# Differential-attention value sums, sub-layer RMS norm and write-out in group_a, moved to a query-on-partitions layout

A Trainium2 kernel in Tile, reviewed for correctness before it was run.

## The reference

~~~python
import math
import jax, jax.numpy as jnp
from jax import lax
import numpy as np
D_MODEL = 1024
BATCH = 1
SEQ = 2048
DEPTH = 1
CHUNK = 64
QBLOCK = 128
HEAD_DIM = 64
MIX_WIDTH = D_MODEL
A_HEADS = 4
A_WIDTH = A_HEADS * 2 * HEAD_DIM
B_HEADS = 8
B_WIDTH = B_HEADS * HEAD_DIM
IN_WIDTH = 6 * 512
D_FF = ((8 * D_MODEL // 3 + 255) // 256) * 256
PLE_DIM = 256
ROPE_THETA = 10000.0
LN_EPS = 1e-5
DEEPNORM_ALPHA = (2.0 * DEPTH) ** 0.25
DEEPNORM_BETA = (8.0 * DEPTH) ** -0.25
kernel_name = "hymba_diff_stickbreak_deepnorm_encoder"
def layer_norm(x, g, b):
    xf = x.astype(jnp.float32)
    mu = jnp.mean(xf, axis=-1, keepdims=True)
    var = jnp.mean(jnp.square(xf - mu), axis=-1, keepdims=True)
    y = (xf - mu) * lax.rsqrt(var + LN_EPS)
    return (y * g.astype(jnp.float32) + b.astype(jnp.float32)).astype(x.dtype)
def rms_norm(x, g):
    xf = x.astype(jnp.float32)
    y = xf * lax.rsqrt(jnp.mean(jnp.square(xf), axis=-1, keepdims=True) + LN_EPS)
    return y * g.astype(jnp.float32)
def rope_tables(seq_len):
    inv_freq = 1.0 / (ROPE_THETA ** (jnp.arange(0, HEAD_DIM, 2, dtype=jnp.float32) / HEAD_DIM))
    ang = jnp.arange(seq_len, dtype=jnp.float32)[:, None] * inv_freq[None, :]
    ang = jnp.concatenate([ang, ang], axis=-1)
    return jnp.cos(ang), jnp.sin(ang)
def apply_rope(t, cos, sin):
    tf = t.astype(jnp.float32)
    t1, t2 = jnp.split(tf, 2, axis=-1)
    rot = jnp.concatenate([-t2, t1], axis=-1)
    return tf * cos[None, :, None, :] + rot * sin[None, :, None, :]
def differential_attention(q, k, v, lam):
    S = q.shape[1]
    scale = 1.0 / math.sqrt(HEAD_DIM)
    vf = v.astype(jnp.float32)
    outs = []
    for blk in range(S // QBLOCK):
        t0, t1 = blk * QBLOCK, (blk + 1) * QBLOCK
        qpos = jnp.arange(t0, t1)
        kpos = jnp.arange(t1)
        mask = (qpos[:, None] // CHUNK) >= (kpos[None, :] // CHUNK)
        s = jnp.einsum('bqhmd,bkhmd->bhmqk', q[:, t0:t1], k[:, :t1]) * scale
        s = jnp.where(mask[None, None, None], s, -jnp.inf)
        pr = jax.nn.softmax(s, axis=-1)
        w = pr[:, :, 0] - lam * pr[:, :, 1]
        outs.append(jnp.einsum('bhqk,bkhe->bqhe', w, vf[:, :t1]))
    return jnp.concatenate(outs, axis=1)
def stick_breaking_attention(q, k, v):
    S = q.shape[1]
    scale = 1.0 / math.sqrt(HEAD_DIM)
    qf, kf, vf = q.astype(jnp.float32), k.astype(jnp.float32), v.astype(jnp.float32)
    outs = []
    for blk in range(S // QBLOCK):
        t0, t1 = blk * QBLOCK, (blk + 1) * QBLOCK
        qpos = jnp.arange(t0, t1)
        kpos = jnp.arange(t1)
        mask = (kpos[None, :] < qpos[:, None])[None, None]
        z = jnp.einsum('bqhd,bkhd->bhqk', qf[:, t0:t1], kf[:, :t1]) * scale
        log_beta = jax.nn.log_sigmoid(z)
        log_1m_beta = jnp.where(mask, -jax.nn.softplus(z), 0.0)
        suffix = lax.cumsum(log_1m_beta, axis=3, reverse=True) - log_1m_beta
        a = jnp.where(mask, jnp.exp(log_beta + suffix), 0.0)
        outs.append(jnp.einsum('bhqk,bkhd->bqhd', a, vf[:, :t1]))
    return jnp.concatenate(outs, axis=1)
def setup_inputs(seed: int = 0) -> dict:
    key = jax.random.key(seed)
    ks = jax.random.split(key, 24)
    f32 = jnp.float32
    nrm = lambda k, shape, s: jax.random.normal(k, shape, f32) * s
    gain = lambda k, shape: 1.0 + 0.02 * jax.random.normal(k, shape, f32)
    L, D = DEPTH, D_MODEL
    return {
        "x": jax.random.normal(ks[0], (BATCH, SEQ, D), f32),
        "p": jax.random.normal(ks[1], (DEPTH, BATCH, SEQ, PLE_DIM), f32),
        "ln_emb_g": gain(ks[2], (D,)),
        "ln_emb_b": nrm(ks[3], (D,), 0.02),
        "w_in": nrm(ks[4], (L, D, IN_WIDTH), D ** -0.5),
        "lam_q1": nrm(ks[5], (L, HEAD_DIM), 0.1),
        "lam_k1": nrm(ks[6], (L, HEAD_DIM), 0.1),
        "lam_q2": nrm(ks[7], (L, HEAD_DIM), 0.1),
        "lam_k2": nrm(ks[8], (L, HEAD_DIM), 0.1),
        "subln_g": gain(ks[9], (L, 2 * HEAD_DIM)),
        "w_out": nrm(ks[10], (L, MIX_WIDTH, D), DEEPNORM_BETA * MIX_WIDTH ** -0.5),
        "ln1_g": gain(ks[11], (L, D)),
        "ln1_b": nrm(ks[12], (L, D), 0.02),
        "w_ffn_gate": nrm(ks[13], (L, D, D_FF), D ** -0.5),
        "w_ffn_up": nrm(ks[14], (L, D, D_FF), D ** -0.5),
        "w_ffn_down": nrm(ks[15], (L, D_FF, D), DEEPNORM_BETA * D_FF ** -0.5),
        "ln2_g": gain(ks[16], (L, D)),
        "ln2_b": nrm(ks[17], (L, D), 0.02),
        "w_ple_gate": nrm(ks[18], (L, D, D), D ** -0.5),
        "b_ple_gate": nrm(ks[19], (L, D), 0.02),
        "w_ple_proj": nrm(ks[20], (L, PLE_DIM, D), DEEPNORM_BETA * PLE_DIM ** -0.5),
        "ln3_g": gain(ks[21], (L, D)),
        "ln3_b": nrm(ks[22], (L, D), 0.02),
    }
def reference(x, p, ln_emb_g, ln_emb_b, w_in, lam_q1, lam_k1, lam_q2, lam_k2, subln_g, w_out,
              ln1_g, ln1_b, w_ffn_gate, w_ffn_up, w_ffn_down, ln2_g, ln2_b,
              w_ple_gate, b_ple_gate, w_ple_proj, ln3_g, ln3_b):
    B, S, _ = x.shape
    cos, sin = rope_tables(S)
    h = layer_norm(x, ln_emb_g, ln_emb_b)
    for i in range(DEPTH):
        lambda_init = 0.8 - 0.6 * math.exp(-0.3 * i)
        proj = h @ w_in[i]
        aq, ak, av, bq, bk, bv = jnp.split(proj, 6, axis=-1)
        aq = apply_rope(aq.reshape(B, S, 2 * A_HEADS, HEAD_DIM), cos, sin).reshape(B, S, A_HEADS, 2, HEAD_DIM)
        ak = apply_rope(ak.reshape(B, S, 2 * A_HEADS, HEAD_DIM), cos, sin).reshape(B, S, A_HEADS, 2, HEAD_DIM)
        av = av.reshape(B, S, A_HEADS, 2 * HEAD_DIM)
        lam = (jnp.exp(jnp.sum(lam_q1[i].astype(jnp.float32) * lam_k1[i].astype(jnp.float32)))
               - jnp.exp(jnp.sum(lam_q2[i].astype(jnp.float32) * lam_k2[i].astype(jnp.float32)))
               + lambda_init)
        oa = differential_attention(aq, ak, av, lam)
        oa = rms_norm(oa, subln_g[i]) * (1.0 - lambda_init)
        ob = stick_breaking_attention(bq.reshape(B, S, B_HEADS, HEAD_DIM),
                                      bk.reshape(B, S, B_HEADS, HEAD_DIM),
                                      bv.reshape(B, S, B_HEADS, HEAD_DIM))
        mix = jnp.concatenate([oa.reshape(B, S, A_WIDTH), ob.reshape(B, S, B_WIDTH)], axis=-1).astype(h.dtype)
        h = layer_norm(DEEPNORM_ALPHA * h + mix @ w_out[i], ln1_g[i], ln1_b[i])
        f = (jax.nn.silu(h @ w_ffn_gate[i]) * (h @ w_ffn_up[i])) @ w_ffn_down[i]
        h = layer_norm(DEEPNORM_ALPHA * h + f, ln2_g[i], ln2_b[i])
        gate = jax.nn.sigmoid(h @ w_ple_gate[i] + b_ple_gate[i])
        e = p[i] @ w_ple_proj[i]
        h = layer_norm(DEEPNORM_ALPHA * h + gate * e, ln3_g[i], ln3_b[i])
    return h
_first_inputs = setup_inputs
def setup_inputs(seed=0):
    import zlib
    import numpy as np
    out = dict(_first_inputs(seed))
    spreads = {}
    factors = {'lam_q1': 8.0,
     'lam_q2': 3.555,
     'lam_k2': 5.458,
     'subln_g': 8.0,
     'ln1_g': 2.81,
     'ln1_b': 2.848,
     'ln2_g': 2.954,
     'ln2_b': 2.964,
     'b_ple_gate': 8.0,
     'ln3_g': 2.754,
     'ln3_b': 2.828}
    for name, (base, spread) in spreads.items():
        noise = np.random.default_rng([zlib.crc32(name.encode()), seed]).standard_normal(out[name].shape)
        drawn = base * np.exp(spread * noise) if base else spread * noise
        out[name] = __import__('jax').numpy.asarray(drawn.astype(out[name].dtype))
    for name, factor in factors.items():
        out[name] = (out[name] * factor).astype(out[name].dtype)
    return out
_narrow_inputs = setup_inputs
def setup_inputs(seed=0):
    out = dict(_narrow_inputs(seed))
    wider = {'lam_q1': 11.95,
     'ln2_g': 3.24,
     'ln2_b': 3.23,
     'b_ple_gate': 12.0,
     'ln3_g': 3.1,
     'ln3_b': 3.1}
    for name, times in wider.items():
        mean = out[name].mean()
        out[name] = (mean + times * (out[name] - mean)).astype(out[name].dtype)
    return out
_drawn_inputs = setup_inputs
def setup_inputs(seed=0):
    import zlib
    import numpy as np
    out = dict(_drawn_inputs(seed))
    spreads = {}
    factors = {'lam_q1': 8.0}
    for name, (base, spread) in spreads.items():
        noise = np.random.default_rng([zlib.crc32(name.encode()), seed]).standard_normal(out[name].shape)
        drawn = base * np.exp(spread * noise) if base else spread * noise
        out[name] = __import__('jax').numpy.asarray(drawn.astype(out[name].dtype))
    for name, factor in factors.items():
        out[name] = (out[name] * factor).astype(out[name].dtype)
    return out
~~~

## The kernel before

This version passed the check below.

Parts that the change does not touch are left out, as marked.

~~~python
import math
from contextlib import ExitStack
import numpy as np
import concourse.bass as bass
import concourse.tile as tile
from concourse import mybir
from concourse.masks import make_identity
F32 = mybir.dt.float32
F32R = mybir.dt.float32r
AF = mybir.ActivationFunctionType
ALU = mybir.AluOpType
AX = mybir.AxisListType
PSUM = bass.MemoryType.PSUM
DRAM = bass.MemoryType.DRAM
S = 2048
D = 1024
KT = D // 128
FF = 2816
NF = FF // 128
PLE = 256
TG = 512
NTG = S // TG
EPS = 1e-5
ALPHA = 2.0 ** 0.25
NEG = -1e30
LAM_INIT = 0.8 - 0.6 * math.exp(-0.3 * 0)
RS = 2.0 ** -11
PE = mybir.EngineType.PE
TAIL, GAP, EARLY = 0.25, 4.0, 1
LEADS = [(0.8, 3.0, (('b', 0, (0, 8), 1.3), ('a', (0, 1), (0, 4), 2.5), ('a', (2, 3), (0, 2), 1.2), ('a', (2, 3), (2, 4), 1.2))),
# ... lines 31 to 34 left out
class Ring:
# ... lines 36 to 39 left out
    def tile(self, shape, dtype, name, tag):
        p = self.slots[self.i % len(self.slots)]
        self.i += 1
        return p.tile(shape, dtype, name=name, tag=tag, bufs=self.sizes[id(p)])
class Order:
    def __init__(self, tc):
        self.tc = tc
    def after(self, later, earlier):
        self.tc.add_manual_dep(later, earlier, mybir.DependencyInfo(
            mybir.DependencyClass.NoSync, mybir.DependencyReason.DATA), reason="Order")
    def traced(self, since):
# ... lines 51 to 56 left out
        return res
    def last(self):
        return next(i.name for i in reversed(self.tc.nc.cur_bb.bb.instructions) if i.engine == PE)
class Beside(Order):
    def __init__(self, tc, start, may):
        super().__init__(tc)
        self.start, self.may = start, may
        self.items, self.marks, self.kind = [], [], None
        self.end, self.pos, self.n = 0.0, 0.0, 0
    def lead(self, share, slack, items, cost=None, fresh=True):
        self.pos, self.items = self.end if fresh else min(self.pos, self.end), list(items)
        self.begin()
        self.share = share * (self.end - self.pos) / cost if cost else share
        self.pos -= self.share * slack
    def begin(self):
        while self.items and self.may(self.items[0]):
# ... lines 73 to 78 left out
            for c in self.start(*item[:3]):
                self.end += c * item[3]
                self.marks.append((self.end, self.last()))
    def fill(self, g):
        while True:
            self.begin()
            while self.n < len(self.marks) - 1 and self.marks[self.n + 1][0] <= self.pos:
                self.n += 1
            last = self.last()
            try:
                c = next(g)
            except StopIteration:
                return
            if self.marks and self.marks[self.n][0] <= self.pos:
                for i in self.traced(last):
                    self.after(i, self.marks[self.n][1])
            self.pos += self.share * c
class Tables(Order):
    def __init__(self, tc, scrap, src):
        super().__init__(tc)
        self.scrap, self.src = scrap, src
        self.func, self.gate, self.ops = None, None, []
    def run(self, func, **kw):
        act = self.tc.nc.scalar
        if func != self.func:
            g = act.activation(out=self.scrap, in_=self.src, func=func).ins
            for i in self.ops:
                self.after(g, i)
            self.func, self.gate, self.ops = func, g.name, []
        i = act.activation(func=func, **kw).ins
        self.after(i, self.gate)
        self.ops.append(i.name)
def trunk(tc, ctx, a, out):
    nc = tc.nc
    vec, act, pe, pool, sync = nc.vector, nc.scalar, nc.tensor, nc.gpsimd, nc.sync
    def f(t):
        return t.bitcast(F32)
    def pools(es, side="left"):
        return lambda n, bufs, **kw: es.enter_context(
            tc.tile_pool(name=n, bufs=bufs, reuse_waits="tile", side=side, **kw))
    const = ctx.enter_context(tc.tile_pool(name="const", bufs=1))
    dram = ctx.enter_context(tc.tile_pool(name="scratch", bufs=1, space=DRAM))
    h0_d = dram.tile([S, D], F32, name="h0_d")
    qA_d = dram.tile([8, 2, 64, S], F32, name="qA_d")
    kA_d = dram.tile([8, 2, 64, S], F32, name="kA_d")
    qB_d = dram.tile([4, 2, 128, S], F32, name="qB_d")
    kB_d = dram.tile([8, 2, 64, S], F32, name="kB_d")
    vA_d = dram.tile([S, 4, 2, 128], F32, name="vA_d")
    vB_d = dram.tile([S, 8, 2, 64], F32, name="vB_d")
    mix_d = dram.tile([KT, 128, S], F32, name="mix_d")
    hT_d = dram.tile([NTG - 1, KT, 128, 2, TG], F32, name="hT_d")
    ident = const.tile([128, 128], F32, name="ident")
    make_identity(nc, ident)
    maskB = const.tile([128, 128], F32, name="maskB")
    pool.memset(maskB, 0.0)
    pool.affine_select(out=maskB, in_=maskB, pattern=[[-1, 128]], base=-1, channel_multiplier=1,
                       compare_op=ALU.is_ge, fill=NEG)
    maskA = maskB[:, 63:64]
    mhalf = const.tile([128, 4], F32, name="mhalf")
    pool.memset(mhalf, -0.5)
    epst = const.tile([128, 1], F32, name="epst")
    pool.memset(epst, EPS)
    ones = const.tile([128, 1], F32, name="ones")
    pool.memset(ones, 1.0)
    scrap = const.tile([128, 1], F32, name="scrap")
    pl = pools(ctx)
    rp, wpa, hp0 = pl("raw", 3), pl("wa", 5), pl("hT", 8)
    acc, gu, att, avp = (pl(n, b, space=PSUM) for n, b in (("acc", 2), ("gu", 2), ("att", 3), ("avp", 1)))
    four = Ring((acc, 2), (gu, 2))
    tables = Tables(tc, scrap, epst)
    def bank(p, shape, name):
        return p.tile(shape, F32, name=name, tag="bank")
    def mm3(ps, lh, ll, rh, rl, first, last):
        pe.matmul(ps, lh, rh, start=first, stop=False)
        pe.matmul(ps, lh, rl, start=False, stop=False)
        pe.matmul(ps, ll, rh, start=False, stop=last)
    def split(src, hi, lo, lo_eng=None, scale=None):
        if scale is None:
            act.activation(out=hi, in_=src, func=AF.Copy)
            (lo_eng or vec).tensor_tensor(out=lo, in0=src, in1=f(hi), op=ALU.subtract)
        else:
            act.activation(out=hi, in_=src, func=AF.Copy, scale=scale)
            (lo_eng or vec).scalar_tensor_tensor(out=lo, in0=src, scalar=scale, in1=f(hi),
                                                 op0=ALU.mult, op1=ALU.subtract)
    def load_gb(gp, *names):
        res = []
        for name in names:
            row = []
            for i in range(2):
                t = gp.tile([128, 512], F32, name="gb", tag="gb")
                sync.dma_start(out=t, in_=a[name][:, 512 * i:512 * i + 512].to_broadcast([128, 512]))
                row.append(t)
            res.append(row)
        return res
    hs = [slice(0, 512), slice(512, 1024)]
    def layer_norm(sp, src, dst, g, b):
        st = sp.tile([128, 2, 6], F32, name="st", tag="st")
        for j in range(2):
            vec.bn_stats(out=st[:, j], in_=src[:, hs[j]])
        mv = sp.tile([128, 2], F32, name="mv", tag="mv")
        vec.bn_aggr(out=mv, in_=st)
        rstd = sp.tile([128, 2], F32, name="rstd", tag="rstd")
        vec.tensor_scalar(out=rstd[:, 1:2], in0=mv[:, 1:2], scalar1=EPS, scalar2=None, op0=ALU.add)
        pool.tensor_tensor(out=rstd[:, 0:1], in0=rstd[:, 1:2], in1=mhalf[:, 0:1], op=ALU.pow)
        for j in range(2):
            vec.scalar_tensor_tensor(out=src[:, hs[j]], in0=src[:, hs[j]], scalar=mv[:, 0:1], in1=g[j],
                                     op0=ALU.subtract, op1=ALU.mult)
        for j in range(2):
            vec.scalar_tensor_tensor(out=dst[:, hs[j]], in0=src[:, hs[j]], scalar=rstd[:, 0:1], in1=b[j],
                                     op0=ALU.mult, op1=ALU.add)
    def to_T(hp, src_tiles, res):
        for k in range(KT):
            ps = bank(att, [128, TG], "ps")
            for j in (3, 0, 1, 2):
                pe.transpose(ps[:, 128 * j:128 * j + 128], src_tiles[j][:, 128 * k:128 * k + 128], ident)
            t = hp.tile([128, 2, TG], F32R, name="hT", tag="hT")
            split(ps, t[:, 0], t[:, 1])
            res.append(t)
            yield 0.44
    def load_w(wp, src, tag="w"):
        n = list(src.shape[1:])
        raw = rp.tile([128] + n, F32, name="raw", tag="raw")
        sync.dma_start(out=raw, in_=src)
        w = wp.tile([128, 2] + n, F32R, name="w", tag=tag)
        split(raw, w[:, 0], w[:, 1], lo_eng=pool)
        return w
    def drain(g):
# ... lines 206 to 225 left out
    def project(c, hT, tg, wp, op, pp, js=None, ws=None):
        c0 = tg * TG
        if c in (0, 1):
            cs = op.tile([128, 2, TG], F32, name="cs", tag="cs", bufs=1)
            sync.dma_start(out=cs[:, 0], in_=a["cos"][:, c0:c0 + TG])
            sync.dma_start(out=cs[:, 1], in_=a["sin"][:, c0:c0 + TG])
            dst = qA_d if c == 0 else kA_d
            for j in js:
                ws = ws or w_cols(wp, 512 * c + 256 * j, 256)
                ps = []
                for hf in range(2):
                    p_ = bank(pp, [128, TG], "pj")
                    m0 = 128 * hf
                    for k in range(KT):
                        mm3(p_, ws[k][:, 0, m0:m0 + 128], ws[k][:, 1, m0:m0 + 128],
                            hT[k][:, 0], hT[k][:, 1], k == 0, k == KT - 1)
                        yield 0.65
                    ps.append(p_)
                t = [op.tile([128, 2, TG], F32, name=f"rt{i}", tag="hl") for i in range(2)]
                for i in range(2):
                    vec.tensor_tensor(out=t[i][:, 0], in0=ps[i], in1=cs[:, i], op=ALU.mult)
                    vec.tensor_tensor(out=t[1 - i][:, 1], in0=ps[i], in1=cs[:, 1 - i], op=ALU.mult)
                pool.tensor_tensor(out=t[0][:, 0], in0=t[0][:, 0], in1=t[1][:, 0], op=ALU.subtract)
                pool.tensor_tensor(out=t[0][:, 1], in0=t[0][:, 1], in1=t[1][:, 1], op=ALU.add)
                for hf in range(2):
                    hl = op.tile([128, 2, TG], F32R, name="hl", tag="hl")
                    split(t[0][:, hf], hl[:, 0], hl[:, 1], scale=0.125 if c == 0 else None)
                    for i in range(4):
                        sync.dma_start(out=dst[4 * j + i, :, 32 * hf:32 * hf + 32, c0:c0 + TG].rearrange("s d t -> d s t"),
                                       in_=f(hl[32 * i:32 * i + 32]))
            return
        if c in (3, 4):
            for j in range(2):
                ws = w_cols(wp, 512 * c + 256 * j, 256)
                for m in range(2 * j, 2 * j + 2):
                    p_ = bank(pp, [128, TG], "pj")
                    m0 = 128 * (m % 2)
                    for k in range(KT):
                        mm3(p_, ws[k][:, 0, m0:m0 + 128], ws[k][:, 1, m0:m0 + 128],
                            hT[k][:, 0], hT[k][:, 1], k == 0, k == KT - 1)
                        yield 0.65
                    hl = op.tile([128, 2, TG], F32R, name="hl", tag="hl")
                    split(p_, hl[:, 0], hl[:, 1], scale=0.125 if c == 3 else None)
                    if c == 3:
                        sync.dma_start(out=qB_d[m, :, :, c0:c0 + TG].rearrange("s p t -> p s t"), in_=f(hl))
                    else:
                        for i in range(2):
                            sync.dma_start(out=kB_d[2 * m + i, :, :, c0:c0 + TG].rearrange("s d t -> d s t"),
                                           in_=f(hl[64 * i:64 * i + 64]))
            return
        nh, hd, dst, n = (4, 128, vA_d, 512) if c == 2 else (4, 64, vB_d, 256)
        for i in range(512 // n):
            if n == 256:
                ws = w_cols(wp, 512 * c + n * i, n)
            for j in range(4):
                p_ = bank(pp, [128, n], "pj")
                t0 = 128 * j
                for k in range(KT):
                    mm3(p_, hT[k][:, 0, t0:t0 + 128], hT[k][:, 1, t0:t0 + 128],
                        ws[k][:, 0], ws[k][:, 1], k == 0, k == KT - 1)
                    yield 0.65 * n / 512
                hl = op.tile([128, nh, 2, hd], F32R, name="hl", tag="hl")
                split(p_.rearrange("p (h e) -> p h e", h=nh), hl[:, :, 0], hl[:, :, 1])
                sync.dma_start(out=dst[c0 + t0:c0 + t0 + 128, 4 * i:4 * i + 4], in_=f(hl))
    def stage_embed(hp, op):
        with ExitStack() as es:
# ... lines 292 to 295 left out
            def load_x(tg, j):
                ht = xp.tile([128, D], F32, name="ht", tag="ht")
                r0 = tg * TG + j * 128
                sync.dma_start(out=ht, in_=a["x"][r0:r0 + 128])
                return ht
            def embed(tg, j, ht):
                layer_norm(sp, ht, ht, *gb)
                r0 = tg * TG + j * 128
                sync.dma_start(out=h0_d[r0:r0 + 128], in_=ht)
                return ht
            wres = {}
# ... lines 307 to 310 left out
            def chunks(tg, hT, cs):
                for c in cs:
                    yield from project(c, hT, tg, None, op, four, (0,), weights(c))
            def spill(tg, hT):
                for k in range(KT):
                    sync.dma_start(out=hT_d[tg - 1, k], in_=f(hT[k]))
            def turn(tg, hT):
                tiles = [embed(tg, j, load_x(tg, j)) for j in range(4)]
# ... lines 319 to 321 left out
            def turn_first(tg, hT):
                hT.extend(hp.tile([128, 2, TG], F32R, name="hT", tag="hT") for _ in range(KT))
                xs = [load_x(tg, 0)]
                gb.extend(load_gb(gp, "ln_emb_g", "ln_emb_b"))
                for j in range(4):
                    if j + 1 < 4:
# ... lines 328 to 331 left out
                    for i in range(2):
                        ps = bank(att, [128, 4, 128], "ps")
                        for k in range(4):
                            pe.transpose(ps[:, k], ht[:, 512 * i + 128 * k:512 * i + 128 * k + 128], ident)
                        for k in range(4):
                            t = hT[4 * i + k][:, :, 128 * j:128 * j + 128]
# ... lines 338 to 350 left out
    QG = 256
    def group_a(qgs, heads, st, kp, ep, e1p, wp, sp, sc, tp):
        kept = st["kept"]
        def keep(what, load):
# ... lines 355 to 359 left out
        for h in range(*heads):
            for qg in qgs:
                box = []
                gens = [(scores_a(h, qg, box, kp, ep, e1p, sp, sc, keep), 4 * (qg * 2 + 1.5) * 128 * 2 / 2400 + 0.2)]
                if st["sums"]:
                    gens.append(st["sums"])
                if st["tail"]:
                    gens.append((tail_a(*st["tail"], sp, tp), 1.0, TAIL))
                yield from merged(*gens)
                st["tail"], st["next"] = st["next"], []
                st["sums"] = (sums_a(h, qg, box, st["next"], kp, wp, sp, tp, keep), (qg + 1) * 1.07, 0.25)
        if st["ends"]():
            yield from merged(st["sums"], (tail_a(*st["tail"], sp, tp), 1.0, TAIL))
            yield from tail_a(*st["next"], sp, tp)
            st.update(sums=None, tail=None, next=None)
    def key_tile(kp, h, m, k0):
        kt = kp.tile([128, 512], F32R, name="kt", tag="kt", bufs=4)
        sync.dma_start(out=f(kt), in_=kA_d[2 * h + m, :, :, k0:k0 + 512].rearrange("s d t -> (s d) t"))
        return kt
    def value_tile(kp, h, i):
        vt = kp.tile([128, 4, 2, 128], F32R, name="vt", tag="vt", bufs=2)
        sync.dma_start(out=f(vt), in_=vA_d[128 * i:128 * i + 512, h].rearrange("(t p) s e -> p t s e", p=128))
        return vt
    def query_tile(kp, src, n):
        qt = kp.tile([128, 2, n], F32R, name="qt", tag="qt", bufs=4 if n == QG else 2)
        for r in range(2):
            sync.dma_start(out=f(qt[64 * r:64 * r + 64]), in_=src.rearrange("s d t -> d s t"))
        return qt
    def scores_a(h, qg, box, kp, ep, e1p, sp, sc, keep):
        q0 = qg * QG
        nk = [q0 + 128, q0 + 256]
        parts = range(0, nk[1], 512)
        es_, ls = {}, {}
        for m in (1, 0):
            qt = query_tile(kp, qA_d[2 * h + m, :, :, q0:q0 + QG], QG)
            mx = []
            for t in range(2):
                es_[m, t] = [(e1p if m else ep)() for _ in range(0, nk[t], 1024)]
                mx.append(sp.tile([128, 4], F32, name="mx", tag="mx"))
            for i, k0 in enumerate(parts):
                kt = keep(("k", h, m, k0), lambda: key_tile(kp, h, m, k0))
                for t in range(2):
                    w = min(512, nk[t] - k0)
                    diag = k0 + w == nk[t]
                    ps = bank(sc, [128, 512], "ps")
                    ks, qs = kt[:, :w], slice(128 * t, 128 * t + 128)
                    pe.matmul(ps[:, :w], qt[:, 0, qs], ks, start=True, stop=False)
                    pe.matmul(ps[:, :w], qt[:, 1, qs], ks, start=False, stop=True)
                    if diag:
                        vec.tensor_scalar(out=ps[:, w - 64:w], in0=ps[:, w - 64:w], scalar1=maskA, scalar2=None, op0=ALU.add)
                    e0 = k0 % 1024
                    vec.tensor_scalar(out=es_[m, t][k0 // 1024][:, e0:e0 + w], in0=ps[:, :w], scalar1=-1.0,
                                      scalar2=mx[t][:, i - 1:i] if i else 3.0e38, op0=ALU.mult, op1=ALU.min,
                                      accum_out=mx[t][:, i:i + 1])
                    yield w * 2 / 2400
            for t in range(2):
                l = sp.tile([128, 3], F32, name="l", tag="l")
                for i, e in enumerate(es_[m, t]):
                    e = e[:, :min(nk[t] - 1024 * i, 1024)]
                    tables.run(AF.Exp, out=e, in_=e, scale=-1.0, bias=mx[t][:, len(parts) - 1:len(parts)],
                               accum_out=l[:, i:i + 1])
                if len(es_[m, t]) > 1:
                    vec.tensor_tensor(out=l[:, 2:3], in0=l[:, 0:1], in1=l[:, 1:2], op=ALU.add)
                    l = l[:, 2:3]
                ls[m, t] = l[:, 0:1]
        l0s = sp.tile([128, 2], F32, name="l0s", tag="l0s")
        for t in range(2):
            r = sp.tile([128, 1], F32, name="r", tag="r")
            vec.reciprocal(out=r, in_=ls[1, t])
            vec.scalar_tensor_tensor(out=r, in0=ls[0, t], scalar=neglam, in1=r, op0=ALU.mult, op1=ALU.mult)
            vec.tensor_scalar(out=l0s[:, t:t + 1], in0=ls[0, t], scalar1=RS, scalar2=None, op0=ALU.mult)
            for i, (e0, e1) in enumerate(zip(es_[0, t], es_[1, t])):
                ks = slice(0, min(nk[t] - 1024 * i, 1024))
                vec.scalar_tensor_tensor(out=e0[:, ks], in0=e1[:, ks], scalar=r, in1=e0[:, ks],
                                         op0=ALU.mult, op1=ALU.add)
        box.extend((es_[0, 0], es_[0, 1], l0s))
    def sums_a(h, qg, box, tail, kp, wp, sp, tp, keep):
        q0 = qg * QG
        ws, l0s = box[:2], box[2]
        av = bank(avp, [128, QG], "av")
        last = q0 // 128 + 1
        def turned(i):
            ps = bank(tp, [128, 2, QG], "pt")
            wt = wp.tile([128, 2, 2, QG], F32R, name="wt", tag="wt", bufs=2)
            for u in range(2):
                for j in range(2):
                    if i + u <= q0 // 128 + j:
                        k = i + u
                        pe.transpose(ps[:, u, 128 * j:128 * j + 128],
                                     ws[j][k // 8][:, 128 * (k % 8):128 * (k % 8) + 128], ident)
            if i + 1 < last:
                split(ps, wt[:, 0], wt[:, 1])
            else:
                split(ps[:, 0], wt[:, 0, 0], wt[:, 1, 0])
                split(ps[:, 1, 128:], wt[:, 0, 1, 128:], wt[:, 1, 1, 128:])
            return wt
        wts = [turned(0)]
        yield 0.43
        for i in range(0, last + 1, 2):
            if i % 4 == 0:
                vt = keep(("v", h, i), lambda: value_tile(kp, h, i))
            if i + 2 <= last:
                wts.append(turned(i + 2))
            wt = wts.pop(0)
            for u in range(2):
                c0 = 128 if i + u == last else 0
                mm3(av[:, c0:], vt[:, (i + u) % 4, 0], vt[:, (i + u) % 4, 1],
                    wt[:, 0, u, c0:], wt[:, 1, u, c0:], i + u == 0, i + u == last)
            yield 1.07 if i + 2 <= last else 0.64
        y = sp.tile([128, QG], F32, name="y", tag="y", bufs=2)
        act.activation(out=y, in_=av, func=AF.Copy)
        sq = sp.tile([128, QG], F32, name="sq", tag="sq", bufs=1)
        act.activation(out=sq, in_=av, func=AF.Square, scale=RS)
        tail.extend((h, q0, y, sq, l0s))
    def tail_a(h, q0, y, sq, l0s, sp, tp):
        ss = bank(tp, [128, 2], "ss")
        for t in range(2):
            pe.matmul(ss[:, t:t + 1], sq[:, 128 * t:128 * t + 128], ones, start=True, stop=True)
        le = sp.tile([128, 2], F32, name="le", tag="le", bufs=2)
        vec.scalar_tensor_tensor(out=le, in0=l0s, scalar=EPS, in1=l0s, op0=ALU.mult, op1=ALU.mult)
        den = sp.tile([128, 2], F32, name="den", tag="den", bufs=2)
        vec.scalar_tensor_tensor(out=den, in0=ss, scalar=1.0 / 128.0, in1=le, op0=ALU.mult, op1=ALU.add)
        rst = sp.tile([128, 2], F32, name="rst", tag="rst", bufs=2)
        pool.tensor_tensor(out=rst, in0=den, in1=mhalf[:, 0:2], op=ALU.pow)
        yield 0.5
        rb = bank(tp, [128, QG], "rb")
        for t in range(2):
            pe.transpose(rb[:, 128 * t:128 * t + 128], rst[:, t:t + 1].to_broadcast([128, 128]), ident)
        vec.scalar_tensor_tensor(out=y, in0=y, scalar=gs2, in1=rb, op0=ALU.mult, op1=ALU.mult)
        sync.dma_start(out=mix_d[h, :, q0:q0 + QG], in_=y)
        yield 0.4
    rot = [0]
    def group_b(tg, heads, ep, oms, sp, kp, wp, op, sc, tp):
        q0 = tg * TG
        blocks = [(h, c, sub) for h in range(*heads) for c in range(tg, -1, -1) for sub in range(2)]
        st = {}
        def scores(blk, u):
            h, c, sub = blk
            if sub == 0 and u == 0:
                if c == tg:
                    qt = query_tile(kp, qB_d[h // 2, :, 64 * (h % 2):64 * (h % 2) + 64, q0:q0 + TG], TG)
                    cy = sp.tile([128, 4], F32, name="cy", tag="cy") if tg else None
                    st["q"] = qt, cy
                kt = kp.tile([128, 512], F32R, name="kt", tag="kt", bufs=2)
                sync.dma_start(out=f(kt), in_=kB_d[h, :, :, 512 * c:512 * c + 512].rearrange("s d t -> (s d) t"))
                vt = kp.tile([128, 4, 2, 64], F32R, name="vt", tag="vt", bufs=3)
                sync.dma_start(out=f(vt), in_=vB_d[512 * c:512 * c + 512, h].rearrange("(t p) s e -> p t s e", p=128))
                st["k"] = kt, vt
            qt, cy = st["q"]
            kt, vt = st["k"]
            if u == 0:
                st[blk] = [], vt
            t = 2 * sub + u
            diag = c == tg
            w = 128 * (t + 1) if diag else 512
            ps = bank(sc, [128, 512], "ps")
            pe.matmul(ps[:, :w], qt[:, 0, 128 * t:128 * t + 128], kt[:, :w], start=True, stop=False)
            pe.matmul(ps[:, :w], qt[:, 1, 128 * t:128 * t + 128], kt[:, :w], start=False, stop=True)
            if diag:
                vec.tensor_tensor(out=ps[:, w - 128:w], in0=ps[:, w - 128:w], in1=maskB, op=ALU.add)
            om = oms[rot[0] % len(oms)]
            rot[0] += 1
            be = ep.tile([128, 512], F32, name="be", tag="be", bufs=6)
            pr = ep.tile([128, 513], F32, name="pr", tag="pr", bufs=2)
            tables.run(AF.Sigmoid, out=om[:, 512 - w:512], in_=ps[:, :w], scale=-1.0)
            tables.run(AF.Sigmoid, out=be[:, :w], in_=ps[:, :w])
            rev = om[:, 512:511 - w if w < 512 else None:-1]
            vec.tensor_tensor_scan(out=pr[:, w::-1], data0=rev, data1=ps[:, 0:1].to_broadcast([128, w + 1]),
                                   initial=1.0 if diag else cy[:, t:t + 1], op0=ALU.mult, op1=ALU.bypass)
            if c:
                vec.tensor_copy(out=cy[:, t:t + 1], in_=pr[:, 0:1])
            pool.tensor_tensor(out=be[:, :w], in0=be[:, :w], in1=pr[:, 1:w + 1], op=ALU.mult)
            st[blk][0].append(be)
            return w * 2 / 2400
        def turned(blk, p):
            h, c, sub = blk
            ws, vt = st[blk]
            pt = bank(tp, [128, 2, 256], "pt")
            wt = wp.tile([128, 2, 2, 256], F32R, name="wt", tag="wt")
            cut = c == tg and p == sub
            for u in range(2):
                for j in range(1, u - 1 if cut else -1, -1):
                    i = 2 * p + u
                    pe.transpose(pt[:, u, 128 * j:128 * j + 128], ws[j][:, 128 * i:128 * i + 128], ident)
            if cut:
                split(pt[:, 0], wt[:, 0, 0], wt[:, 1, 0])
                split(pt[:, 1, 128:], wt[:, 0, 1, 128:], wt[:, 1, 1, 128:])
            else:
                split(pt, wt[:, 0], wt[:, 1])
            return wt, cut
        def sums(blk, p, wt, cut):
            h, c, sub = blk
            vt = st[blk][1]
            if c == tg and sub == 0 and p == 0:
                st["av"] = bank(avp, [128, TG], "av")
            av = st["av"]
            for u in range(2):
                i = 2 * p + u
                c0 = 128 if cut and u else 0
                o = av[:, 256 * sub + c0:256 * sub + 256]
                vs = vt[:, i].rearrange("p s e -> p (s e)")
                pe.matmul(o, vs, wt[:, 0, u, c0:], start=c == tg and sub == 0 and i == 0, stop=False)
                pe.matmul(o, vs, wt[:, 1, u, c0:], start=False, stop=c == 0 and sub == 1 and i == pairs(blk) * 2 - 1)
        def pairs(blk):
            return blk[2] + 1 if blk[1] == tg else 2
        def finish(h):
            av = st["av"]
            y = op.tile([64, TG], F32, name="yb", tag="y")
            act.activation(out=y, in_=av[64:128], func=AF.Copy)
            vec.tensor_tensor(out=y, in0=av[0:64], in1=y, op=ALU.add)
            r0 = 64 * (h % 2)
            sync.dma_start(out=mix_d[4 + h // 2, r0:r0 + 64, q0:q0 + TG], in_=y)
        steps = [(blk, p) for blk in blocks for p in range(pairs(blk))]
        after = dict(zip(blocks, blocks[1:]))
        yield scores(blocks[0], 0)
        yield scores(blocks[0], 1)
        yield scores(blocks[1], 0)
        wt = turned(*steps[0])
        yield 0.44
        for n, (blk, p) in enumerate(steps):
            first, last = p == 0, p == pairs(blk) - 1
            nb = after.get(blk)
            if first and nb:
                yield scores(nb, 1)
            if last and nb and nb in after:
                yield scores(after[nb], 0)
            nx = turned(*steps[n + 1]) if n + 1 < len(steps) else None
            sums(blk, p, *wt)
            wt = nx
            yield 0.87
            if last and blk[1] == 0 and blk[2] == 1:
                finish(blk[0])
    def b_pools(es, name):
# ... lines 593 to 596 left out
        for i in range(2):
            om = cp.tile([128, 513], F32, name=f"om{i}")
            pool.memset(om[:, 512:513], 1.0)
            oms.append(om)
        return lambda tg, heads, sc, tp: group_b(tg, heads, ep, oms, sp, kp, wp, op, sc, tp)
    def a_pools(es, name, n, ends, *more):
        pl = pools(es, "right")
        kp, ep, wp, sp = pl(name + "k", 2), pl(name + "e", n), pl(name + "w", 2), pl(name + "s", 6)
        turn = [0]
        def e0():
            turn[0] += 1
            p, tag = ((ep, "e"), more[0])[turn[0] % 2]
            return p.tile([128, 1024], F32, name="e0", tag=tag)
        def e1():
            return more[1][0].tile([128, 1024], F32, name="e1", tag=more[1][1])
        st = dict(kept={}, sums=None, tail=None, next=None, ends=ends)
        return lambda qgs, heads, sc, tp: group_a(qgs, heads, st, kp, e0, e1, wp, sp, sc, tp)
    wps, accs = [Ring((wpa, 5))], [acc]
    def load_mix(tg):
        ts = []
        for k in range(KT):
            raw = rp.tile([128, TG], F32, name="mraw", tag="raw")
            sync.dma_start(out=raw, in_=mix_d[k, :, tg * TG:tg * TG + TG])
            t = (hx if tg and k < 4 else hp0).tile([128, 2, TG], F32R, name="mT", tag="hT")
            split(raw, t[:, 0], t[:, 1], lo_eng=pool)
            ts.append(t)
        return lambda k, j, s: ts[k][:, s, 128 * j:128 * j + 128]
    def turn_rows(src, ts):
        for i in range(2):
            ps = bank(att, [128, 4, 128], "ps")
            for k in range(4):
                pe.transpose(ps[:, k], src[:, 512 * i + 128 * k:512 * i + 128 * k + 128], ident)
            t = (hp0 if len(ts) < 4 else hx).tile([128, 2, 4, 128], F32R, name="rT", tag="hT")
            split(ps, t[:, 0], t[:, 1])
# ... lines 631 to 635 left out
    def summed(x, ws, j):
        ps = bank(accs[0], [128, 512], "acc")
        n = len(ws)
        for i, w in enumerate(ws):
            mm3(ps, x(i, j, 0), x(i, j, 1), w[:, 0], w[:, 1], i == 0, i == n - 1)
            yield 0.65
        return ps
    def wide(x, name, fh, use):
        ps = [bank(four, [128, 512], "acc") for _ in range(4)]
        for k in range(KT):
            w = w_tile(name, k, fh)
            for j in range(4):
                mm3(ps[j], x(k, j, 0), x(k, j, 1), w[:, 0], w[:, 1], k == 0, k == KT - 1)
                if k == KT - 1:
                    use(j, ps[j])
            yield 2.6
    def done(g):
        try:
            while True:
                next(g)
        except StopIteration as e:
            return e.value
    def add_to(s, ps, first):
        if first:
            vec.scalar_tensor_tensor(out=s, in0=s, scalar=ALPHA, in1=ps, op0=ALU.mult, op1=ALU.add)
        else:
            vec.tensor_tensor(out=s, in0=s, in1=ps, op=ALU.add)
    def load_h0(tg):
        ht = []
        for j in range(4):
            t = tk.tile([128, D], F32, name="tok", tag="tok")
            r0 = tg * TG + 128 * j
            sync.dma_start(out=t, in_=h0_d[r0:r0 + 128])
            ht.append(t)
        return ht
    def out_proj(ht, x):
        for fh in range(2):
            yield from wide(x, "w_out", fh, lambda j, ps: add_to(ht[j][:, hs[fh]], ps, True))
    def normed(ht, name, then):
        g, b = load_gb(gp, name + "_g", name + "_b")
# ... lines 676 to 681 left out
    def gate_up(m, hT):
        pss = []
        for name in ("w_ffn_gate", "w_ffn_up"):
            ps = bank(gu, [128, TG], "gu")
            for kh in range(2):
                raw = w1.tile([128, 4, 128], F32, name="w1r", tag="w1r", bufs=2)
                sync.dma_start(out=raw, in_=a[name][m, :, 4 * kh:4 * kh + 4])
                w = w1.tile([128, 2, 4, 128], F32R, name="w1", tag="w1")
# ... lines 690 to 695 left out
        sg = op.tile([128, TG], F32, name="sg", tag="sg")
# ... lines 697 to 699 left out
        ft = fp.tile([128, 2, TG], F32R, name="ft", tag="ft")
# ... lines 701 to 722 left out
    def load_p(tg, tp, tag):
        ts = []
        for k in range(2):
            raw = rp.tile([128, TG], F32, name="praw", tag="raw")
            sync.dma_start(out=raw, in_=a["pT"][128 * k:128 * k + 128, tg * TG:tg * TG + TG])
            t = tp.tile([128, 2, TG], F32R, name="pT", tag=tag)
# ... lines 729 to 740 left out
    def ple(tg, h2, x, px):
        bg, = load_gb(gp, "b_ple_gate")
        for fh in range(2):
            gt = [fp.tile([128, 2, 512], F32, name="gt", tag="ft") for _ in range(2)]
# ... lines 745 to 750 left out
    def last(tg, h2, px, gx):
        h2T = []
        es_ = [tk.tile([128, D], F32, name="e", tag="tok") for _ in range(4)]
# ... lines 754 to 760 left out
        def gates(j):
            gt = fp.tile([128, D], F32, name="gt", tag="ft")
# ... lines 763 to 775 left out
    neglam = const.tile([128, 1], F32, name="neglam")
    gs2 = const.tile([128, 1], F32, name="gs2")
    with tc.tile_pool(name="lamp", bufs=1) as lp:
        lam = lp.tile([128, 4, 64], F32, name="lam")
        for j, n in enumerate(("lam_q1", "lam_k1", "lam_q2", "lam_k2")):
            sync.dma_start(out=lam[:, j], in_=a[n].to_broadcast([128, 64]))
        pr = lp.tile([128, 2, 64], F32, name="pr")
        vec.tensor_tensor(out=pr, in0=lam[:, 0:4:2], in1=lam[:, 1:4:2], op=ALU.mult)
        sm = lp.tile([128, 2], F32, name="sm")
        vec.tensor_reduce(out=sm, in_=pr, axis=AX.X, op=ALU.add)
        ee = lp.tile([128, 2], F32, name="ee")
# ... lines 787 to 789 left out
        gcol = lp.tile([128, 1], F32, name="gcol")
# ... lines 791 to 794 left out
    def load_hT(tg):
        res = []
        for k in range(KT):
            t = (hp0 if tg == 2 else hx if k < 4 else hpb).tile([128, 2, TG], F32R, name="hTq", tag="hT")
# ... lines 799 to 802 left out
    COLS = ((0, 1), (3,), (4,), (5,))
# ... lines 804 to 861 left out
_ORDER = ["x", "pT", "ln_emb_g", "ln_emb_b", "w_in", "cos", "sin", "lam_q1", "lam_k1", "lam_q2", "lam_k2",
          "subln_g", "w_out", "ln1_g", "ln1_b", "w_ffn_gate", "w_ffn_up", "w_ffn_down", "ln2_g", "ln2_b",
          "w_ple_gate", "b_ple_gate", "w_ple_proj", "ln3_g", "ln3_b"]
def layout(inputs):
# ... lines 866 to 883 left out
    o["cos"] = np.tile(np.cos(ang), (4, 1))
    o["sin"] = np.tile(np.sin(ang), (4, 1))
# ... lines 886 to 890 left out
def kernel(**inputs):
# ... lines 892 to 896 left out
    for name, v in lay.items():
        arrays[f"in_{name}_dram"] = v
        aps[name] = nc.dram_tensor(f"in_{name}_dram", v.shape, mybir.dt.from_np(v.dtype), kind="ExternalInput").ap()
    out = nc.dram_tensor("out_0_dram", (S, D), F32, kind="ExternalOutput").ap()
# ... lines 901 to 905 left out
~~~

## The change

The value sums of the differential heads now use the transposed weights as the stationary operand and stream the high and low halves of V together as 256 columns. Each product then lands with queries on partitions. The mean square of the RMS norm comes from a Square activation with `accum_out` instead of a matmul against `ones`. The rows are scaled by `rst` while queries are on partitions, and the result is transposed once and scaled by `gs2` as it leaves PSUM.

~~~diff
--- before.py
+++ after.py
@@ -137,10 +137,8 @@
     mhalf = const.tile([128, 4], F32, name="mhalf")
     pool.memset(mhalf, -0.5)
     epst = const.tile([128, 1], F32, name="epst")
     pool.memset(epst, EPS)
-    ones = const.tile([128, 1], F32, name="ones")
-    pool.memset(ones, 1.0)
     scrap = const.tile([128, 1], F32, name="scrap")
     pl = pools(ctx)
     rp, wpa, hp0 = pl("raw", 3), pl("wa", 5), pl("hT", 8)
     acc, gu, att, avp = (pl(n, b, space=PSUM) for n, b in (("acc", 2), ("gu", 2), ("att", 3), ("avp", 1)))
@@ -435,9 +433,9 @@
         box.extend((es_[0, 0], es_[0, 1], l0s))
     def sums_a(h, qg, box, tail, kp, wp, sp, tp, keep):
         q0 = qg * QG
         ws, l0s = box[:2], box[2]
-        av = bank(avp, [128, QG], "av")
+        av = bank(avp, [128, 2, 256], "av")
         last = q0 // 128 + 1
         def turned(i):
             ps = bank(tp, [128, 2, QG], "pt")
             wt = wp.tile([128, 2, 2, QG], F32R, name="wt", tag="wt", bufs=2)
@@ -461,33 +459,38 @@
             if i + 2 <= last:
                 wts.append(turned(i + 2))
             wt = wts.pop(0)
             for u in range(2):
-                c0 = 128 if i + u == last else 0
-                mm3(av[:, c0:], vt[:, (i + u) % 4, 0], vt[:, (i + u) % 4, 1],
-                    wt[:, 0, u, c0:], wt[:, 1, u, c0:], i + u == 0, i + u == last)
+                v = vt[:, (i + u) % 4]
+                for t in range(1 if i + u == last else 0, 2):
+                    w = wt[:, :, u, 128 * t:128 * t + 128]
+                    pe.matmul(av[:, t], w[:, 0], v.rearrange("p s e -> p (s e)"), start=i + u == t == 0, stop=False)
+                    pe.matmul(av[:, t, 0:128], w[:, 1], v[:, 0], start=False, stop=i + u == last)
             yield 1.07 if i + 2 <= last else 0.64
-        y = sp.tile([128, QG], F32, name="y", tag="y", bufs=2)
-        act.activation(out=y, in_=av, func=AF.Copy)
-        sq = sp.tile([128, QG], F32, name="sq", tag="sq", bufs=1)
-        act.activation(out=sq, in_=av, func=AF.Square, scale=RS)
-        tail.extend((h, q0, y, sq, l0s))
-    def tail_a(h, q0, y, sq, l0s, sp, tp):
-        ss = bank(tp, [128, 2], "ss")
+        y = sp.tile([128, 2, 128], F32, name="y", tag="y", bufs=1)
+        act.activation(out=y, in_=av[:, :, 128:], func=AF.Copy)
+        vec.tensor_tensor(out=y, in0=av[:, :, 0:128], in1=y, op=ALU.add)
+        tail.extend((h, q0, y, l0s))
+    def tail_a(h, q0, y, l0s, sp, tp):
+        yt = sp.tile([128, QG], F32, name="yt", tag="yt", bufs=2)
+        ss = sp.tile([128, 2], F32, name="ss", tag="ss", bufs=2)
         for t in range(2):
-            pe.matmul(ss[:, t:t + 1], sq[:, 128 * t:128 * t + 128], ones, start=True, stop=True)
+            act.activation(out=yt[:, 128 * t:128 * t + 128], in_=y[:, t], func=AF.Square, scale=RS,
+                           accum_out=ss[:, t:t + 1])
         le = sp.tile([128, 2], F32, name="le", tag="le", bufs=2)
         vec.scalar_tensor_tensor(out=le, in0=l0s, scalar=EPS, in1=l0s, op0=ALU.mult, op1=ALU.mult)
         den = sp.tile([128, 2], F32, name="den", tag="den", bufs=2)
         vec.scalar_tensor_tensor(out=den, in0=ss, scalar=1.0 / 128.0, in1=le, op0=ALU.mult, op1=ALU.add)
         rst = sp.tile([128, 2], F32, name="rst", tag="rst", bufs=2)
         pool.tensor_tensor(out=rst, in0=den, in1=mhalf[:, 0:2], op=ALU.pow)
+        for t in range(2):
+            vec.tensor_scalar(out=y[:, t], in0=y[:, t], scalar1=rst[:, t:t + 1], scalar2=None, op0=ALU.mult)
         yield 0.5
         rb = bank(tp, [128, QG], "rb")
         for t in range(2):
-            pe.transpose(rb[:, 128 * t:128 * t + 128], rst[:, t:t + 1].to_broadcast([128, 128]), ident)
-        vec.scalar_tensor_tensor(out=y, in0=y, scalar=gs2, in1=rb, op0=ALU.mult, op1=ALU.mult)
-        sync.dma_start(out=mix_d[h, :, q0:q0 + QG], in_=y)
+            pe.transpose(rb[:, 128 * t:128 * t + 128], y[:, t], ident)
+        act.activation(out=yt, in_=rb, func=AF.Copy, scale=gs2)
+        sync.dma_start(out=mix_d[h, :, q0:q0 + QG], in_=yt)
         yield 0.4
     rot = [0]
     def group_b(tg, heads, ep, oms, sp, kp, wp, op, sc, tp):
         q0 = tg * TG
~~~

## The check

The check is the build for the chip, then a run in the instruction-level simulator with its race detector on. The run must end, and the outputs must be finite and agree with the reference within bounds. The ways it can end:

A. it passes
B. a data race: two accesses to the same memory (SBUF, PSUM or DRAM) that nothing orders, a PSUM bank conflict among them
C. a semaphore race: a wait that different increments can meet, or an increment or clear that is not ordered with a wait and can change what the wait sees
D. deadlock or hang: instructions wait on each other for ever, whether the build finds the cycle, the simulator stops, or the run times out
E. NaN or inf turns up in an output or on the way
F. wrong values: finite, but they differ from the reference by more than the check allows
G. a read of memory that was never written or still holds another tile's data, or an access out of bounds
H. the build refuses the kernel: no space, an operand or instruction that the hardware rules do not allow, or a check of the builder such as low-precision accumulation
I. the chip stops the program with an error

## The review, before the run

**PSUM bank `av`.** `[128, 2, 256]` fp32 is exactly 2 KiB, one bank. `start=i + u == t == 0` is a chained comparison, true only for i+u = 0 and t = 0. That matmul clears the written bits of the whole bank and writes columns 0–255. The first write of `av[:, 1]` has start False, finds its bits clear and overwrites. The Trainium skill, page "PSUM — Partial Sum Buffer", lists this as a working idiom for groups on disjoint columns. The `wl·vh` product then adds onto columns 0–127 of each half.

Order inside the bank comes from same-bank tracking on one tile. `group_b` already opens its second half with start False and reads a half that never had stop. Here stop falls on the last matmul in program order.

**Causal edge.** `last = 2*qg + 1` is odd, so the final trip has i = last−1. At i+u = last only t = 1 runs, which matches `turned`, where `wt[:, :, 1, 0:128]` is left unwritten. For qg = 0, k = 0 feeds t = 0 and 1, and k = 1 feeds t = 1 only. No unwritten weights are read.

**Operands.** `w[:, 0]` is [k, q], a 128×128 stationary. `v.rearrange("p s e -> p (s e)")` is 256 contiguous F32R columns. The three terms wh·vh, wh·vl and wl·vh are those of the old `mm3`.

**Evacuation.** ACT copies `av[:, :, 128:]` into `y`, then DVE adds `av[:, :, 0:128]` to `y`. The read of `y` orders DVE after ACT, so the two never share the bank at once. DVE has one PSUM input. The next `av` waits for the release.

**`y` with `bufs=1`.** This is the place that deserves the least trust. In one `merged` call, `sums_a` of group n−1 writes `y` at its end, while `tail_a` of group n−2 still reads the older `y` up to its transposes.

- The `sums_a` yields total 0.43 + 1.07·qg + 0.64 = 1.07·(qg+1), its declared cost, so `y` is written at full progress. The tail's second part comes after 0.5 of a cost of 1.0, which should be traced earlier; `merged` itself is not shown.
- If the order were reversed, the tail would need DVE, Pool, ACT, PE and one `tp` slot. None of those waits on the new `y`.
- The next `sums_a` starts only after the whole `merged` call ends, so a wait on `av` cannot hold up that tail.
- The old `sq` also had one buffer across the same overlap.
- The closing path drains `sums` with the older tail and then runs the last tail alone.

**`yt`, `ss`.** `yt` is first a throwaway output of Square, then is rewritten by Copy on the same engine and stored; two buffers cover the DMA. `ss` columns are written by `accum_out` without a memset, as `l` already is for Exp. `tail_a` takes four values plus pools, matching `tail.extend((h, q0, y, l0s))`.

**RMS norm.** `ss`, `l0s`, `den` and `rst` all have queries on partitions, column t for tile t. `Square(scale=RS)` gives the same sum as the old matmul. `y*rst` is about 2^11 times the normalised value, so the scale held in `gs2` still fits. After the transpose, partitions are e, as `scale=gs2` and `mix_d[h, :, q0:q0+QG]` need. Squares are scaled by RS as before, so a large lambda brings no new overflow.

**Engine rules.** The Trainium skill, page "ScalarE: Activation LUTs", allows a per-partition pointer scale. Square was already used here, and Copy already ran with an immediate scale. The PE writes both halves of `rb` and ACT alone reads it.

**Space.** Old `y` and `sq` took 2+1 KiB; new `y` and `yt` take 1+2 KiB. `ss` adds two padded slots, about 64 bytes, and dropping `ones` returns about 32. A refusal would need SBUF full to within tens of bytes. No visible line still uses `ones`; the hidden parts leave a small doubt.

Semaphores are all Tile's; none is hand-written here.

Chances: A 88%, B 1%, C 0.5%, D 3%, E 1%, F 2.5%, G 1%, H 2.5%, I 0.5%.

Forecast: A

## The result

The version passed the check. It also gave the right result on a Trainium2 chip.

## Which parts matter

Each of these was run through the same check:

- the change without its part at lines 141 to 142 (from `ones = const.tile([128, 1], F32, name="ones")`) of the kernel before: passed the check
- the change without its part at lines 487 to 489 (from `pe.transpose(rb[:, 128 * t:128 * t + 128], rst[:, t:t + 1].to_broadcas`) of the kernel before: gave wrong values ("output 0 (1, 2048, 1024): relative error 1.398e+00 (under 2e-2 is asked for); farthest at (0, 30, 850): -12.57555103302002 for 7.609434604644775")

## Why

The change holds because the new layout is consistent from the matmul to the store, and because the flags on the shared bank match the loop order.

**Layout.** With `w[:, 0]` stationary, `av` has queries on partitions and the head dimension along the free axis. `ss`, `l0s`, `den` and `rst` use the same form, so `scalar1=rst[:, t:t + 1]` scales the right rows. `pe.transpose(rb[:, 128 * t:128 * t + 128], y[:, t], ident)` then puts the head dimension on partitions, as `scale=gs2` and `mix_d[h, :, q0:q0+QG]` need.

The run that kept the old three lines at 487 to 489 decides this part. It stored `y` untransposed, after multiplying by a row gain meant for the other layout and by `rst` again, along the wrong axis. It gave a relative error of 1.398.

**Start flag.** `start=i + u == t == 0` is true for one matmul per `av` tile. That matmul clears the written bits of all 2 KiB and writes columns 0 to 255. The first write of `av[:, 1]` finds clear bits and overwrites. The small slip would be `start=i + u == 0`. The t = 1 matmul of key tile 0 would then clear the bits of the t = 0 half, and key tile 1 would overwrite the sum of key tile 0. With qg = 0 the t = 0 half has only key tile 0, so only from qg = 1 on is there such a sum to overwrite (not run).

**Causal edge.** `last` is 2·qg + 1, so it falls on u = 1. `turned` leaves the t = 0 half of that slot of `wt` unwritten, and `range(1 if i + u == last else 0, 2)` skips it. A plain `range(2)` would read bytes this tile never wrote (not run).

**Reading the bank.** ACT copies `av[:, :, 128:]` into `y`, and DVE reads `y` when it adds `av[:, :, 0:128]`. That dependence keeps the two engines out of the bank at the same moment.

**Scale.** `Square` with `scale=RS` gives, up to rounding, the sum that the matmul against `ones` gave. The old product was y·gs2·rst and the new one is y·rst·gs2, so only the rounding order moved.

**`y` with `bufs=1`.** `sums_a` of one group writes `y` at its end, in the same `merged` call in which `tail_a` of the group before still reads the old `y`. Tile makes the new write wait for the release, which follows the transposes. The passing run shows that this wait resolves.

**`ones`.** The run that kept its allocation also passed, so removing it is tidying and frees no space the rest needs.

The evidence does not settle the order in which `merged` traces the tail's second part against the write of `y`. It does not show the error that was reached, the SBUF left over, or any gain in time.

## On a chip

The check already looks for PSUM bank conflicts; of physical PSUM, the Trainium skill, page "PSUM — Partial Sum Buffer", says that bits persist between kernels and that a collision is not arbitrated. In the code, the one start matmul on all 128 partitions removes the dependence of `av` on old bits, and the read of `y` separates ACT from DVE. The run on a Trainium2 chip gave the right result, which supports both.

## The review in hindsight

The forecast was right. The step that decided it was following one layout through `av`, `ss`, `rst`, `rb` and `mix_d`, together with reading the chained comparison as one start per bank. The run with the old lines 487 to 489 confirms that the layout is what the tail depends on.

One argument was weaker than it looked: "The old `sq` also had one buffer across the same overlap." The last read of `sq` was in the first part of `tail_a`, before `yield 0.5`. The last read of the new `y` is the transposes after that yield, so the single buffer is now held longer than `sq` was. The passing run shows no harm, but the comparison did not close the doubt. The order inside `merged`, which bears on it, is in lines left out above.

The space doubt was counted against the bytes that dropping `ones` returns. The run that kept `ones` passed, so those bytes were not needed.

## What to carry to other kernels

When a matmul swaps its stationary and moving operands, follow the new partition axis through every later per-partition scalar, transpose and store; stages left in the old layout can give finite but wrong values, as the run with the old tail lines shows. When two accumulation groups are open at once in one PSUM bank, on the same partitions and disjoint columns, count the matmuls whose start flag is true: only the first one issued there may have it, because each such matmul clears the bits of the whole bank on the quadrants it writes. When a buffer count drops to one, compare its new last read with its next write, and do not rest on another buffer whose last read came earlier.
